# A change to a kernel

A Trainium2 kernel in Tile for eight cores. Each change is traced through the code before it is run; then its result is given, and at the end why.

## The inputs

From the reference program:

~~~python
D_MODEL = 1024
BATCH = 1
SEQ = 512
DEPTH = 2
N_A_LAYERS = DEPTH // 2
N_B_LAYERS = DEPTH - N_A_LAYERS
GDN_HEADS = 8
GDN_DK = 128
GDN_DV = 128
D_QK = GDN_HEADS * GDN_DK
D_VA = GDN_HEADS * GDN_DV
GDN_CONV_CH = 2 * D_QK + D_VA
GDN_IN = 2 * D_QK + 2 * D_VA + 2 * GDN_HEADS
CONV_WIDTH = 4
CHUNK = 64
MLA_HEADS = 8
Q_LORA = 512
KV_LORA = 256
D_NOPE = 128
D_ROPE = 64
D_V = 128
ROPE_THETA = 10000.0
Q_BLOCK = 128
N_EXPERTS = 64
TOP_K = 8
N_GROUPS = 8
TOPK_GROUPS = 4
D_EXPERT = 256
D_SHARED = 256
ROUTED_SCALE = 2.5
EXPERT_BLOCK = 128
DN_ALPHA = (2 * DEPTH) ** 0.25
DN_BETA = (8 * DEPTH) ** -0.25
EPS = 1e-6
LN_EPS = 1e-5
F32 = jnp.float32
kernel_name = 'yoco_gdn_mla_moe_deepnorm'
~~~

The reference program's inputs, by name, type and shape, before any split over the cores:

~~~text
x: bfloat16 [1, 512, 1024]
a_w_in: bfloat16 [1, 1024, 4112]
a_conv_w: bfloat16 [1, 4, 3072]
a_A_log: bfloat16 [1, 8]
a_dt_bias: bfloat16 [1, 8]
a_onorm_w: bfloat16 [1, 128]
a_w_out: bfloat16 [1, 1024, 1024]
b_w_dq: bfloat16 [1, 1024, 512]
b_qnorm_w: bfloat16 [1, 512]
b_w_uq: bfloat16 [1, 512, 1536]
b_w_o: bfloat16 [1, 1024, 1024]
kv_w_dkv: bfloat16 [1024, 320]
kv_norm_w: bfloat16 [256]
kv_w_ukv: bfloat16 [256, 2048]
ln1_g: bfloat16 [2, 1024]
ln1_b: bfloat16 [2, 1024]
ln2_g: bfloat16 [2, 1024]
ln2_b: bfloat16 [2, 1024]
moe_w_router: bfloat16 [2, 1024, 64]
moe_router_bias: bfloat16 [2, 64]
moe_w_gate: bfloat16 [2, 64, 1024, 256]
moe_w_up: bfloat16 [2, 64, 1024, 256]
moe_w_down: bfloat16 [2, 64, 256, 1024]
moe_ws_gate: bfloat16 [2, 1024, 256]
moe_ws_up: bfloat16 [2, 1024, 256]
moe_ws_down: bfloat16 [2, 256, 1024]
~~~

## The kernel

This version passes the check below. Parts that the changes do not touch are left out, as marked.

~~~python
import ml_dtypes
import numpy as np
from concourse import mybir
import concourse.bass as bass
from concourse.kernels.custom_comms.mesh import (
    tile_mesh_allgather_device,
    tile_mesh_alltoall_device,
)
AXES = ("core_a", "core_b", "hbm")
GROUPS = [list(range(8))]
DT = mybir.dt
BF, F16, F32 = DT.bfloat16, DT.float16, DT.float32
Alu = mybir.AluOpType
AF = mybir.ActivationFunctionType
AX = mybir.AxisListType
ALPHA = 4.0 ** 0.25
EPS = 1e-6
LN_EPS = 1e-5
NEG = -1e30
NBUF = 6
CAPS = (96, 112)
AHEAD = ({0: ((5, "u"), (5, "d")), 1: ((6, "g"), (6, "u")), 2: ((6, "d"),), 3: ((7, "g"),), 4: ((7, "u"),)},
         {0: ((5, "u"), (5, "d")), 2: ((6, "g"), (6, "u")), 3: ((6, "d"),), 4: ((7, "g"),), 5: ((7, "u"),)})
def input_shard_spec():
    return {
        "a_A_log": (None, AXES),
        "a_dt_bias": (None, AXES),
        "b_w_uq": (None, None, AXES),
        "kv_w_ukv": (None, AXES),
        "moe_w_gate": (None, AXES, None, None),
        "moe_w_up": (None, AXES, None, None),
        "moe_w_down": (None, AXES, None, None),
    }
def _mask_pack():
    p = np.arange(128)
    j, i = p[:, None], p[None, :]
    m_eq = np.where(i >= j, 0.0, NEG)
    m_el = np.where(i > j, 0.0, NEG)
    m_ca = np.where(i <= j, 0.0, NEG)
    lv = []
    for l in range(7):
        b = 1 << l
        lv.append(-((j // (2 * b) == i // (2 * b)) & ((j // b) % 2 == 0) & ((i // b) % 2 == 1)).astype(np.float32))
    return np.concatenate([m_ca, m_eq, m_el] + lv, 1).astype(ml_dtypes.bfloat16)
def _sel_pack():
    p = np.arange(24)
    sel = [np.repeat((p % 8 == n)[:, None].astype(np.float32), 128, 1) for n in range(8)]
    return np.concatenate(sel + [-t for t in sel[4:]], 1).astype(ml_dtypes.bfloat16)
def _parity_pack():
    p, r = np.arange(128)[:, None], np.arange(8)[None, :]
    return np.where(p // 64 == r % 2, 2.5, 0.0).astype(np.float32)
def _rope_pack():
    inv = 1.0 / (10000.0 ** (np.arange(0, 64, 2, dtype=np.float32) / 64))
    ang = (np.arange(512, dtype=np.float32)[:, None] * inv[None, :]).astype(np.float32)
    cos, sin = np.cos(ang).T, np.sin(ang).T
    return np.concatenate([cos, cos, -sin, sin], 0).astype(np.float32)
def kernel(tc, ins, outs):
    nc = tc.nc
    V, S, G, T, D = nc.vector, nc.scalar, nc.gpsimd, nc.tensor, nc.sync
    pid_d = nc.sync.partition_id()
    pid_v = nc.vector.partition_id()
    pid_g = nc.gpsimd.partition_id()
    def bc(ap, shape):
        return ap.to_broadcast(shape)
    def wview(t):
        return t.rearrange("(k p) c -> p k c", p=128)
    with tc.sbuf_pool(name="main", bufs=1) as pool, tc.psum_pool(name="ps", bufs=4) as psum:
        uid = [0]
        SYNC = mybir.DependencyInfo(mybir.DependencyClass.Sync, mybir.DependencyReason.DATA)
        def load(out, in_, after=None, **kw):
            i = D.dma_start(out=out, in_=in_, **kw)
            if after is not None:
                tc.add_manual_dep(i.ins, after.ins.name, SYNC, reason="keep bulk loads off the exchanges")
            return i
        def sb(shape, dt, name):
            return pool.tile(shape, dt, name=name)
        one_tag = [False]
        def ps(shape=(128, 512), dt=F32, tag=None):
            uid[0] += 1
            tag = tag or ("ps" if one_tag[0] else ("ps", "pp", "pq", "pp")[uid[0] % 4])
            return psum.tile(list(shape), dt, name="ps%d" % uid[0], tag=tag, bufs=4 if tag == "pp" else 2)
        def warm(n, after=None, rhs=None):
            w = ps(tag="pp")
            for i in range(n):
                mm = T.matmul(w[:], lhsT=id_bf[:], rhs=lvm[:, 0:4, :] if rhs is None else rhs, start=True, stop=True)
                if i == 0 and after is not None:
                    tc.add_manual_dep(mm.ins, after.ins.name, SYNC, reason="PE clock")
        S.preload_act_table_set("natural_log_exp_and_others")
        x_tok = pool.tile([128, 4, 1024], BF, name="x_tok", tag="xa")
# ... lines 90 to 93 left out
        wq = pool.tile([128, 8, 4, 128], BF, name="w_in_qkvz", tag="yr")
        def load_w(n):
            D.dma_start(out=wq[:, :, n, :], in_=w_in[:, :, bass.ds(pid_d * 128 + n * 1024, 128)])
# ... lines 97 to 123 left out
        w_out = pool.tile([128, 8, 1024], BF, name="w_out", tag="wo")
        D.dma_start(out=w_out[:], in_=wview(ins["a_w_out"][0]))
        lnrow = sb([70, 128], BF, "lnrow")
        for n, nm in enumerate(["ln1_g", "ln1_b", "ln2_g", "ln2_b"]):
# ... lines 128 to 131 left out
        def load_shared(l, after=None):
            o = moe_w[l]
            o["router"] = pool.tile([128, 8, 64], BF, name="w_router%d" % l, tag="router")
            load(o["router"][:], wview(ins["moe_w_router"][l]), after)
            o["rbias"] = pool.tile([128, 64], BF, name="rbias%d" % l)
            load(o["rbias"][:], ins["moe_router_bias"][l:l + 1, :].to_broadcast([128, 64]), after)
            o["sg"] = pool.tile([128, 8, 256], BF, name="sg%d" % l, tag="sg")
            o["su"] = pool.tile([128, 8, 256], BF, name="su%d" % l, tag="su")
            o["sd"] = pool.tile([128, 2, 1024], BF, name="sd%d" % l, tag="sd")
# ... lines 141 to 144 left out
        def load_gu(l, e, after=None, after_u=None):
            gu = pool.tile([128, 8, 512], BF, name="gu%d_%d" % (e, l), tag="wgu", bufs=NBUF)
            load(gu[:, :, 0:256], wview(ins["moe_w_gate"][l, e]), after)
            load(gu[:, :, 256:512], wview(ins["moe_w_up"][l, e]), after_u or after)
            moe_w[l]["gu", e] = gu
        def load_part(l, part, after=None):
            e, w = part
            if w == "d":
                load_wd(l, e, after)
                return
            if w == "g":
                moe_w[l]["gu", e] = pool.tile([128, 8, 512], BF, name="gu%d_%d" % (e, l), tag="wgu", bufs=NBUF)
            gu = moe_w[l]["gu", e]
            if w == "g":
                load(gu[:, :, 0:256], wview(ins["moe_w_gate"][l, e]), after)
            else:
                load(gu[:, :, 256:512], wview(ins["moe_w_up"][l, e]), after)
        def load_wd(l, e, after=None):
            wd = pool.tile([128, 2, 1024], BF, name="wd%d_%d" % (e, l), tag="wd", bufs=NBUF)
            load(wd[:], wview(ins["moe_w_down"][l, e]), after)
            moe_w[l]["d", e] = wd
        def load_experts(l, es, after=None):
            for e in es:
                load_gu(l, e, after)
                load_wd(l, e, after)
# ... lines 170 to 220 left out
        xds = [nc.dram_tensor("xdram%d" % l, [512, 1024], F16) for l in range(2)]
        ydram = [nc.dram_tensor("ydram%s" % t, [640, 1024], F16) for t in "ab"]
# ... lines 223 to 230 left out
        def zero_fill(after):
            for t in range(2):
                for a in range(1, 5):
                    load(ydram[t][a * 128:(a + 1) * 128, :], zer[:], after)
        stage = [tc.sbuf_pool(name="gdn", bufs=1)]
        cur = [stage[0].__enter__()]
        def sb(shape, dt, name):
            return cur[0].tile(shape, dt, name=name)
        def next_stage(nm):
            stage[0].__exit__(None, None, None)
            stage[0] = tc.sbuf_pool(name=nm, bufs=1)
            cur[0] = stage[0].__enter__()
        man = tc.manual_schedule(engines={mybir.EngineType.Activation, mybir.EngineType.PE, mybir.EngineType.DVE})
        man.__enter__()
# ... lines 245 to 251 left out
        def proj_mm(n, p, ks):
            for k in ks:
                T.matmul(p[:], lhsT=wq[:, k, n, :], rhs=xT[:, k, :], start=(k == 0), stop=(k == 7))
        def conv_in(n, p):
            pr = cur[0].tile([128, 516], F16, name="proj%d" % n, tag="proj", bufs=2)
            G.memset(pr[:, 0:3], 0.0)
            V.tensor_copy(pr[:, 3:515], p[:])
            return pr
        def conv(n, pr, tag=None, p2=None, ws=range(4)):
            p2 = p2 or ps(tag=tag)
            for w in ws:
                T.matmul(p2[:], lhsT=diag[:, n, w, :], rhs=pr[:, w:w + 512], start=(w == 0), stop=(w == 3))
            return p2
        def act_silu(n, p2):
            o = sb([128, 512], F16, "qkv%d" % n)
            S.activation(o[:], p2[:], AF.Silu)
            return o
# ... lines 269 to 323 left out
        sqk = cur[0].tile([128, 512], BF, name="sqk", tag="sq")
# ... lines 325 to 327 left out
        CLR, CKD, CGL, CB = 0, 1, 2, 3
# ... lines 329 to 334 left out
        pEL, pEQ, pRQ = ps(), ps(), ps()
        mbc = lambda n: bc(msk_bf[:, n:n + 1, :], [128, 4, 128])
        T.matmul(pEL[:], lhsT=id_bf[:], rhs=mbc(1), start=True, stop=False)
        for c in range(4):
# ... lines 339 to 351 left out
        rn = cur[0].tile([128, 2, 512], F32, name="rn")
# ... lines 353 to 357 left out
        EL = sb([128, 512], F16, "EL")
        EQ = sb([128, 512], F16, "EQ")
        RQ = sb([128, 512], F16, "RQ")
# ... lines 361 to 367 left out
        LT = sb([128, 4, 128], F16, "LT")
# ... lines 369 to 373 left out
        ltall = pool.tile([128, 7, 4, 128], F16, name="ltall", tag="xa")
        lts = []
        def level_mask(l, eng):
            t = ltall[:, l]
            eng.tensor_tensor(t, LT[:], bc(lvm[:, l:l + 1, :], [128, 4, 128]), op=Alu.mult)
            lts.append(t)
        level_mask(0, V)
# ... lines 381 to 389 left out
        def snap(dst, src, l, q, nm, eng):
            t = cur[0].tile([128, 2, 128], F16, name="%s_%d_%d" % (nm, l, q), tag="%s%d" % (nm, q), bufs=2)
            (S.copy if eng is S else eng.tensor_copy)(t[:], src[:])
            dst[q] = t
        for q, h_ in enumerate(halves):
# ... lines 395 to 402 left out
        def z_part(c):
            for k in range(8):
                T.matmul(hold("z", [128, 4, 128])[:, c, :], lhsT=xT[:, k, c * 128:(c + 1) * 128], rhs=wq[:, k, 3, :],
                         start=(k == 0), stop=(k == 7))
        def fill(l, end):
            if l in (2, 4):
                z_part(l - 2 + end)
                if (l, end) == (4, 1):
                    T.matmul(hold("nq")[:], lhsT=one_bf[:], rhs=sqq[:], start=True, stop=True)
            elif l == 3 and end == 0:
                held["vc"] = conv(2, pr2, tag="pq", ws=(0, 1))
            elif l == 3:
# ... lines 415 to 449 left out
        sqq = cur[0].tile([128, 512], BF, name="sqq", tag="sq")
# ... lines 451 to 453 left out
        def hold(nm, shape=(128, 512), dt=F32):
            if nm not in held:
                held[nm] = ps(shape, dt, tag="pq")
            return held[nm]
# ... lines 458 to 460 left out
        kw = pool.tile([128, 4, 128], F16, name="kw", tag="hhi", bufs=2)
        kd = pool.tile([128, 4, 128], F16, name="kd", tag="hhi", bufs=2)
        vb = pool.tile([128, 4, 128], F16, name="vb", tag="hlo", bufs=2)
        attnT = pool.tile([128, 512], F16, name="attnT", tag="hlo", bufs=2)
        eb = lambda n: bc(ecol[:, n, :].unsqueeze(2), [128, 4, 128])
        for l in range(1, 7):
            M1 = [None, None]
            for q in range(2):
                pm = ps([128, 2, 128], tag="ps")
                for i in range(2):
                    T.matmul(pm[:, i, :], lhsT=lts[l][:, q * 2 + i, :], rhs=Tm[q][:, i, :], start=True, stop=True)
                snap(M1, pm, l, q, "M1", S if q and l not in (2, 5) else V)
            fill(l, 0)
            if l in (2, 6):
                side_work(2 if l == 2 else 5)
            for q in range(2):
# ... lines 477 to 483 left out
                if l < 6:
                    snap(Tm, pT_[q], l, q, "Tm", S if l not in (1, 5) else V)
                snap(A, pA[q], l, q, "Am", V if (q == 0 or l < 6) else S)
            fill(l, 1)
            if l not in (2, 5):
                side_work(l)
        one_tag[0] = False
        plr = ps([128, 70], BF)
        T.transpose(plr[:], lnrow[:], id_bf[0:70, 0:70])
        lnpq = pool.tile([128, 70], F32, name="lnpq")
        V.tensor_copy(lnpq[:], plr[:])
        hT = pool.tile([128, 8, 64], F32, name="hT_x", tag="h", bufs=2)
# ... lines 496 to 508 left out
        vn0 = cur[0].tile([128, 128], F16, name="vn0", tag="vn", bufs=2)
        V.tensor_copy(vn0[:], pu[:, 0, :])
        V.tensor_copy(u[:, 1:4, :], pu[:, 1:4, :])
        ogT = pool.tile([128, 512], F16, name="ogT", tag="oT")
# ... lines 513 to 517 left out
        def put_og(c):
            pT = ps([128, 128], F16)
            T.transpose(pT[:], og[:, c, :], id_h[:])
            return S.copy(ogT[:, c * 128:(c + 1) * 128], pT[:])
        pos = []
        def mul_og(c):
            V.scalar_tensor_tensor(og[:, c, :], pos[c][:], rstd[:, c:c + 1], zs[:, c, :], op0=Alu.mult, op1=Alu.mult)
        for c in range(4):
            cs = slice(c * 128, (c + 1) * 128)
            vn = vn0 if c == 0 else cur[0].tile([128, 128], F16, name="vn%d" % c, tag="vn", bufs=2)
# ... lines 528 to 538 left out
            if c < 3:
                S16n = cur[0].tile([128, 128], F16, name="S16_%d" % c, tag="S16_", bufs=2)
                S32n = cur[0].tile([128, 128], F32, name="S32_%d" % c, tag="S32_", bufs=2)
# ... lines 542 to 548 left out
                        put_og(c - 2)
                    V.scalar_tensor_tensor(S32n[:], S32[:], ecol[:, CGL, c:c + 1], pS[:], op0=Alu.mult, op1=Alu.add)
                S16, S32 = S16n, S32n
            else:
                mul_og(2)
                put_og(1)
            S.activation(sq_j[:], po[:], AF.Square, accum_out=ssq[:, c:c + 1])
            S.activation(rstd[:, c:c + 1], ssq[:, c:c + 1], AF.Ln, scale=1.0 / 128, bias=epsc[:, 0:1])
            S.activation(rstd[:, c:c + 1], rstd[:, c:c + 1], AF.Exp, scale=-0.5)
            pos.append(po)
            warm(2 if c == 3 else 1)
        mul_og(3)
        put_og(2)
        warm(1)
        got_a = put_og(3)
        warm(4)
        def exchange_heads(oT, nm):
            rec = pool.tile([128, 8, 64], F16, name="rec_" + nm, tag="rec")
            tile_mesh_alltoall_device(tc, rec[:], oT[:].rearrange("p (s t) -> p s t", s=8), "R p S t -> S p R t",
                                      replica_groups=GROUPS)
            return rec
        def out_proj(rec, w):
            p = ps([128, 8, 64])
            for d in range(8):
                for h in range(8):
                    T.matmul(p[:, d, :], lhsT=w[:, h, d * 128:(d + 1) * 128], rhs=rec[:, h, :],
                             start=(h == 0), stop=(h == 7))
            return p
        def layer_norm(h_prev, p, which, l, nm):
            yh = [cur[0].tile([128, 4, 64], F32, name="y32%d%s" % (q, nm), tag="yh%d" % q) for q in range(2)]
            y16 = [cur[0].tile([128, 4, 64], F16, name="y16%d%s" % (q, nm), tag="y16%d" % q) for q in range(2)]
            ysq = cur[0].tile([128, 8, 64], BF, name="ysq" + nm, tag="ysq")
            st = ps([128, 2, 64])
            for q in range(2):
                hs = slice(q * 4, q * 4 + 4)
                V.scalar_tensor_tensor(yh[q][:], h_prev[:, hs, :], ALPHA, p[:, hs, :], op0=Alu.mult, op1=Alu.add)
                S.activation(ysq[:, hs, :], yh[q][:], AF.Square)
                (V if q else G).tensor_copy(y16[q][:], yh[q][:])
            for d in range(8):
                T.matmul(st[:, 0, :], lhsT=mean_h[:], rhs=y16[d // 4][:, d % 4, :], start=(d == 0), stop=(d == 7))
            for d in range(8):
                T.matmul(st[:, 1, :], lhsT=mean_bf[:], rhs=ysq[:, d, :], start=(d == 0), stop=(d == 7))
            warm(6 if l and which == 0 else 9)
            mu = st[:, 0, :]
            m2 = sb([128, 64], F32, "m2" + nm)
            S.activation(m2[:], mu, AF.Square)
            var = sb([128, 64], F32, "var" + nm)
            rs = sb([128, 64], F32, "rs" + nm)
            hb = [sb([128, 4, 64], BF, "hb%d" % q) for q in range(2)] if which and l else None
            h = pool.tile([128, 8, 64], F32, name="h" + nm, tag="h", bufs=2)
            hi = pool.tile([128, 8, 64], F16, name="hhi" + nm, tag="hhi", bufs=2)
            lo = pool.tile([128, 8, 64], F16, name="hlo" + nm, tag="hlo", bufs=2)
            halves = (slice(0, 4), slice(4, 8))
            b3 = lambda t: bc(t.unsqueeze(1), [128, 4, 64])
            w3 = lambda n, hs: bc(lnp[:, n, l, hs].unsqueeze(2), [128, 4, 64])
            for q in (1, 0):
                V.tensor_tensor(yh[q][:], yh[q][:], b3(mu), op=Alu.subtract)
                if q == 1:
                    V.tensor_tensor(var[:], st[:, 1, :], m2[:], op=Alu.subtract)
            S.activation(rs[:], var[:], AF.Ln, bias=epsc[:, 1:2])
            S.activation(rs[:], rs[:], AF.Exp, scale=-0.5)
            if which == 0:
                S.preload_act_table_set("sigmoid_and_others")
            for q, hs in enumerate(halves):
                (G if q else V).tensor_tensor(yh[q][:], yh[q][:], w3(2 * which, hs), op=Alu.mult)
            for q in range(2):
                V.tensor_tensor(yh[q][:], yh[q][:], b3(rs[:]), op=Alu.mult)
            if which and l:
                for q, hs in enumerate(halves):
                    V.tensor_tensor(hb[q][:], yh[q][:], w3(2 * which + 1, hs), op=Alu.add)
                return hb, None, None
            for q, hs in enumerate(halves):
                V.tensor_tensor(h[:, hs, :], yh[q][:], w3(2 * which + 1, hs), op=Alu.add)
                S.copy(hi[:, hs, :], h[:, hs, :])
            for hs in halves:
                V.tensor_tensor(lo[:, hs, :], h[:, hs, :], hi[:, hs, :], op=Alu.subtract)
            return h, hi, lo
        def moe(l, h, hi, lo):
            W = moe_w[l]
            nm = "m%d" % l
            CAP = CAPS[l]
            MAXP = -(-512 // CAP)
            got_x, idx_i, hu_i = [], [], []
            pxs = [ps([64, 4, 128], F16) for _ in range(2)]
            for d in range(8):
                T.transpose(pxs[d // 4][:, d % 4, :], hi[:, d, :], id_h[:])
            xs = sb([64, 1024], F16, "xs" + nm)
            for q in range(2):
                (V.tensor_copy if q else S.copy)(xs[:, q * 512:(q + 1) * 512], pxs[q][:].rearrange("p a b -> p (a b)"))
            xdram = xds[l]
            grec = sb([128, 8, 8], F16, "grec" + nm)
            block = tc.collective(replica_groups=GROUPS, shared_outs=[xdram[:, :], grec[:]], sems=2)
            cc = block.__enter__()
            x_inc = cc.remote_dma_broadcast_einops(xdram[:, :], xs[:], remote_sem=cc.sems[0],
                                                   repeat="R p f -> S (R p) f")
            pl = ps([128, 64])
            for half in range(2):
                n = 0
                for src in (hi, lo):
                    for d in range(8):
                        T.matmul(pl[half * 64:half * 64 + 64, :], lhsT=src[:, d, :], rhs=W["router"][:, d, :],
                                 start=(n == 0), stop=(n == 15), tile_position=(0, half * 64))
                        n += 1
            sc = sb([128, 64], F32, "sc" + nm)
            S.activation(sc[:], pl[:], AF.Sigmoid)
            S.preload_act_table_set("silu_and_others")
            bi = sb([128, 64], F32, "bi" + nm)
            V.tensor_tensor(bi[:], sc[:], W["rbias"][:], op=Alu.add)
            m8 = sb([128, 8, 8], F32, "m8" + nm)
            for g in range(8):
                V.max(m8[:, g, :], bi[:, g * 8:(g + 1) * 8])
            gs = sb([128, 8], F32, "gs" + nm)
            V.tensor_tensor(gs[:], m8[:, :, 0], m8[:, :, 1], op=Alu.add)
            gm = sb([128, 8], F32, "gm" + nm)
            V.max(gm[:], gs[:])
            gk = sb([128, 8], F32, "gk" + nm)
            V.tensor_scalar(gk[:], gs[:], gm[:, 3:4], 1.0, op0=Alu.is_ge, op1=Alu.subtract)
            mb = sb([128, 8, 8], F32, "mb" + nm)
            V.scalar_tensor_tensor(mb[:], bc(gk[:].unsqueeze(2), [128, 8, 8]), 1e30, bi[:].rearrange("p (g e) -> p g e", g=8),
                                   op0=Alu.mult, op1=Alu.add)
            t8 = sb([128, 8], F32, "t8" + nm)
            V.max(t8[:], mb[:].rearrange("p g e -> p (g e)"))
            wt = sb([128, 64], F32, "wt" + nm)
            ws = sb([128, 1], F32, "ws" + nm)
            V.scalar_tensor_tensor(wt[:], mb[:].rearrange("p g e -> p (g e)"), t8[:, 7:8], sc[:], op0=Alu.is_ge, op1=Alu.mult,
                                   accum_out=ws[:])
            V.tensor_scalar(ws[:], ws[:], 1e-20, None, op0=Alu.add)
            V.reciprocal(ws[:], ws[:])
            gate = sb([128, 64], F16, "gate" + nm)
            got_w = V.tensor_scalar(gate[:], wt[:], ws[:, 0:1], parc[:, 0:1], op0=Alu.mult, op1=Alu.mult)
            g_inc = cc.remote_dma_broadcast_einops(grec[:], gate[:].rearrange("p (s e) -> p s e", s=8),
                                                   remote_sem=cc.sems[1], rearrange="R p S e -> S p R e")
            cc.wait_inc(cc.sems[0], x_inc, acquire=[xdram[:, :]])
            cc.wait_inc(cc.sems[1], g_inc, acquire=[grec[:]])
            block.__exit__(None, None, None)
            pgu = ps([128, 4, 64])
            for m in range(4):
                w = W["sg"] if m < 2 else W["su"]
                for d in range(8):
                    T.matmul(pgu[:, m, :], lhsT=w[:, d, (m % 2) * 128:(m % 2 + 1) * 128], rhs=hi[:, d, :],
                             start=(d == 0), stop=(d == 7))
            sgl = sb([128, 2, 64], F32, "sgl" + nm)
            S.activation(sgl[:], pgu[:, 0:2, :], AF.Silu)
            hs = sb([128, 2, 64], F16, "hs" + nm)
            sul = sb([128, 2, 64], F32, "sul" + nm)
            S.copy(sul[:], pgu[:, 2:4, :])
            G.tensor_tensor(hs[:], sgl[:], sul[:], op=Alu.mult)
            psh = ps([128, 8, 64])
            for d in range(8):
                for m in range(2):
                    T.matmul(psh[:, d, :], lhsT=W["sd"][:, m, d * 128:(d + 1) * 128], rhs=hs[:, m, :],
                             start=(m == 0), stop=(m == 1))
            warm(2)
            res = sb([128, 8, 64], F32, "res" + nm)
            S.activation(res[:], psh[:], AF.Copy, scale=1.0 / ALPHA)
            G.tensor_tensor(res[:], res[:], h[:], op=Alu.add)
            if l:
                G.tensor_tensor(res[:], res[:], ysum[:], op=Alu.subtract)
            if l:
                slu = [[sb([128, 2, CAP], F16, "slu%d%d" % (i, j)) for j in range(2)] for i in range(2)]
                for t in slu[0] + slu[1]:
                    G.memset(t[:], 0.0)
            tg = sb([128, 4, 8, 2], F16, "tg" + nm)
            G.tensor_copy(tg[:, :, :, 0], bc(tokid[:].unsqueeze(2), [128, 4, 8]))
            g4 = grec[:].rearrange("p (c two) e -> p c two e", two=2)
            sel2 = sb([128, 8, 8], F16, "sel2" + nm)
            V.tensor_scalar(sel2[:], grec[:], 0.0, None, op0=Alu.is_gt)
            s4 = sel2[:].rearrange("p (c two) e -> p c two e", two=2)
            got_g = V.tensor_tensor(tg[:, :, :, 1], g4[:, :, 0, :], g4[:, :, 1, :], op=Alu.add)
            load_part(l, (3, "d"), got_w)
            load_part(l, (4, "g"), got_g)
            sel = sb([128, 4, 8], F16, "sel" + nm)
            V.tensor_scalar(sel[:], tg[:, :, :, 1], 0.0, None, op0=Alu.is_gt)
            ppos = ps([128, 4, 8])
            for t in range(2):
                T.matmul(ppos[:], lhsT=tri_h[:], rhs=s4[:, :, t, :], start=(t == 0), stop=False)
            for c in range(3):
                for t in range(2):
                    T.matmul(ppos[:, c + 1:4, :], lhsT=one_h[:], rhs=bc(s4[:, c:c + 1, t, :], [128, 3 - c, 8]),
                             start=False, stop=(c == 2 and t == 1))
            warm(2)
            posm = sb([128, 4, 8], F32, "posm" + nm)
            V.scalar_tensor_tensor(posm[:], ppos[:], 1.0, sel[:], op0=Alu.add, op1=Alu.mult)
            idx = sb([128, 8], DT.int32, "idx" + nm)
            idg = sb([128, 8], DT.int32, "idg" + nm)
            wsl = sb([128, 8], F32, "wsl" + nm)
            pixs = [ps([128, 8, 2]) for _ in range(2)]
            Xg = []
            Pm = {}
            def gather(ix, suffix):
                xg = cur[0].tile([CAP, 1024], F16, name="xg%s%s" % (suffix, nm), tag="xg", bufs=6 if l else 7)
                G.indirect_dma_start(out=xg[:], out_offset=None, in_=xdram[:, :],
                                     in_offset=bass.IndirectOffsetOnAxis(ap=ix, axis=0))
                return xg
            def slots(px, ig, ix, ws_):
                V.tensor_scalar(ig, px[:, 0:1], -128.0, 0.0, op0=Alu.add, op1=Alu.max)
                V.tensor_scalar(ix, px[:, 0:1], prow[0:CAP, 0:1], None, op0=Alu.max)
                return V.tensor_copy(ws_, px[:, 1:2])
            def look_p(e):
                Pm[e] = cur[0].tile([128, 4, CAP], F16, name="P%d%s" % (e, nm), tag="P", bufs=2)
                for c in range(4):
                    V.tensor_scalar(Pm[e][:, c, :], iota1[:, 0:CAP], posm[:, c, e:e + 1], None, op0=Alu.is_equal)
            def look_m(e):
                for c in range(4):
                    T.matmul(pixs[e % 2][0:CAP, e, :], lhsT=Pm[e][:, c, :], rhs=tg[:, c, e, :], start=(c == 0), stop=(c == 3))
            def look_i(e):
                idx_i.append(slots(pixs[e % 2][0:CAP, e, :], idg[0:CAP, e:e + 1], idx[0:CAP, e:e + 1], wsl[0:CAP, e:e + 1]))
                Xg.append(gather(idg[0:CAP, e:e + 1], "%d" % e))
            man_moe = tc.manual_schedule(engines={mybir.EngineType.PE, mybir.EngineType.DVE, mybir.EngineType.Pool})
            man_moe.__enter__()
            pcnt = ps([128, 8])
            for e in range(5):
                look_p(e)
                look_m(e)
                if e == 0:
                    for c in range(4):
                        T.matmul(pcnt[0:1, :], lhsT=one_h[:, 0:1], rhs=sel[:, c, :], start=(c == 0), stop=(c == 3))
                else:
                    if e < 4:
                        warm(2)
                    look_i(e - 1)
                if e == 2:
                    load_part(l, (4, "u"), idx_i[-1])
                    ncl = counts[l]
                    V.tensor_scalar(ncl[:], pcnt[0:1, :], 1.0, float(CAP), op0=Alu.max, op1=Alu.min)
                    npass = sb([1, 9], F32, "npass" + nm)
                    V.tensor_scalar(npass[:, 0:8], pcnt[0:1, :], float(CAP), None, op0=Alu.is_gt)
            yrec = pool.tile([128, 8, 1024], F16, name="yrec" + nm, tag="xa")
            def send():
                with tc.collective(replica_groups=GROUPS, shared_outs=[yrec[0:64], yrec[64:128]], sems=1) as cc:
                    n = 0
                    for t in range(2):
                        n += cc.remote_dma_broadcast_einops(yrec[t * 64:t * 64 + 64], ydram[t][128:640, :], remote_sem=cc.sems[0],
                                                            rearrange="R (S p) f -> S p R f")
                        if t == 0:
                            tc.add_manual_dep(cc.last_trigger.ins, pause.ins.name, SYNC, reason="last rows first")
                    cc.wait_inc(cc.sems[0], n, acquire=[yrec[0:64], yrec[64:128]])
            def dyn(ap, e, eng=T):
                return ap.shape_from_register(eng.shape_register(e))
            def ex_regs(e):
                for eng in (T, S):
                    n_e = eng.value_load(ncl[0:1, e:e + 1], min_val=1, max_val=CAP)
                    eng.move_shape([eng.shape_register(e)], [[(1, n_e)] if eng is T else [(1, n_e), (CAP, 2)]])
            def ex_in(xg, sfx):
                xt = [cur[0].tile([128, 4, CAP], BF if l else F16, name="xt%s%d%s" % (sfx, i, nm), tag="xt%d" % i, bufs=2)
                      for i in range(2)]
                for half in range(2):
                    p = ps([128, 4, CAP], F16)
                    for d in range(4):
                        c0 = (half * 4 + d) * 128
                        got_x.append(T.transpose(p[:, d, :], xg[:, c0:c0 + 128], id_h[0:CAP, 0:CAP]))
                    (S.copy if half else V.tensor_copy)(xt[half][:], p[:])
                return xt
            def ex_gu(e, gu, xt, sfx):
                p = ps([128, 4, CAP])
                cut = (lambda ap, eng=T: dyn(ap, e, eng)) if l and e is not None else (lambda ap, eng=T: ap)
                for m in range(4):
                    for d in range(8):
                        T.matmul(cut(p[:, m, :]), lhsT=gu[:, d, m * 128:(m + 1) * 128],
                                 rhs=cut(xt[d // 4][:, d % 4, :]), start=(d == 0), stop=(d == 7))
                if l and e is not None:
                    g, u = slu[e % 2]
                    S.activation(cut(g[:], S), cut(p[:, 0:2, :], S), AF.Silu)
                    S.activation(cut(u[:], S), cut(p[:, 2:4, :], S), AF.Copy)
                    return g[:], u[:]
                g = cur[0].tile([128, 2, CAP], F32, name="sl%s%s" % (sfx, nm), tag="sl", bufs=2)
                S.activation(g[:], p[:, 0:2, :], AF.Silu)
                return g[:], p[:, 2:4, :]
            def ex_hu(g, u, sfx):
                t = cur[0].tile([128, 2, CAP], F16, name="hu%s%s" % (sfx, nm), tag="hu", bufs=2)
                hu_i.append(V.tensor_tensor(t[:], g, u, op=Alu.mult))
                return t
            def ex_dn(hu, wd, ix, ws_, table, sfx):
                Y = cur[0].tile([CAP, 1024], F16, name="Y%s%s" % (sfx, nm), tag="Y", bufs=4)
                for hh in range(2):
                    p = ps()
                    for m in range(2):
                        T.matmul(p[0:CAP, :], lhsT=hu[:, m, :], rhs=wd[:, m, hh * 512:(hh + 1) * 512],
                                 start=(m == 0), stop=(m == 1))
                    if hh:
                        done = S.activation(Y[:, 512:1024], p[0:CAP, :], AF.Copy, scale=ws_)
                    else:
                        V.tensor_scalar(Y[:, 0:512], p[0:CAP, :], ws_, None, op0=Alu.mult)
                return done, G.indirect_dma_start(out=ydram[table][:, :], in_=Y[:], in_offset=None, compute_op=Alu.add,
                                                  out_offset=bass.IndirectOffsetOnAxis(ap=ix, axis=0))
            def ex_out(e):
                return ex_dn(hu[e], W["d", e], idx[0:CAP, e:e + 1], wsl[0:CAP, e:e + 1], e % 2, "%d" % e)
            xt, hu = {}, {}
            xt[0] = ex_in(Xg[0], "0")
            for part in ((4, "d"), (5, "g")):
                load_part(l, part, got_x[0])
            if l:
                ex_regs(0)
            warm(1)
            look_i(4)
            for e in range(8):
                if e < 3:
                    look_p(5 + e)
                gu_ps = ex_gu(e, W["gu", e], xt[e], "%d" % e)
                if e < 3:
                    look_m(5 + e)
                if e + 1 < 8:
                    xt[e + 1] = ex_in(Xg[e + 1], "%d" % (e + 1))
                hu[e] = ex_hu(*gu_ps, "%d" % e)
                if e < 3:
                    look_i(5 + e)
                for part in AHEAD[l].get(e, ()):
                    load_part(l, part, hu_i[-1] if l and e else got_x[-1])
                if e > 0:
                    out_i = ex_out(e - 1)[0]
                if e == 5:
                    load_part(l, (7, "d"), out_i if l else hu_i[-1])
                if l and e + 1 < 8:
                    ex_regs(e + 1)
            last = ex_out(7)
            pause = G.memset(zer[:, 0:512], 0.0)
            man_moe.__exit__(None, None, None)
            pcnt = ps([128, 8])
            for c in range(4):
                T.matmul(pcnt[0:1, :], lhsT=one_h[:, 0:1], rhs=sel[:, c, :], start=(c == 0), stop=(c == 3))
            for k in range(2, MAXP):
                V.scalar_tensor_tensor(npass[:, 0:8], pcnt[0:1, :], float(CAP * k), npass[:, 0:8],
                                       op0=Alu.is_gt, op1=Alu.add)
            V.reduce_max(npass[:, 8:9], npass[:, 0:8], axis=AX.X)
            npi = sb([1, 9], DT.int32, "npi" + nm)
            V.tensor_copy(npi[:], npass[:])
            most = nc.values_load(npi[0:1, 8:9], min_val=0, max_val=MAXP - 1)
            with tc.If(most > 0):
                with tc.For_i(0, 8, 1) as ev:
                    n_e = nc.values_load(npi[0:1, bass.ds(ev, 1)], min_val=0, max_val=MAXP - 1)
                    with tc.For_i(0, n_e, 1):
                        pv = posm[:, :, bass.ds(ev, 1)]
                        V.tensor_scalar(pv, pv, -float(CAP), None, op0=Alu.add)
                        posf = cur[0].tile([128, 4], F32, name="posf" + nm, tag="posf")
                        V.tensor_copy(posf[:].unsqueeze(2), pv)
                        tgf = cur[0].tile([128, 4, 2], F16, name="tgf" + nm, tag="tgf")
                        V.tensor_copy(tgf[:].unsqueeze(2), tg[:, :, bass.ds(ev, 1), :])
                        guf = pool.tile([128, 8, 512], BF, name="guf_%d" % l, tag="yr")
                        wdf = pool.tile([128, 2, 1024], BF, name="wdf_%d" % l, tag="rec2")
                        for nmw, dst in (("moe_w_gate", guf[:, :, 0:256]), ("moe_w_up", guf[:, :, 256:512]), ("moe_w_down", wdf[:])):
                            load(dst, ins[nmw][l, bass.ds(ev, 1)].rearrange("o (k p) c -> p (o k) c", p=128))
                        Pf = cur[0].tile([128, 4, CAP], F16, name="Pf" + nm, tag="P", bufs=2)
                        for c in range(4):
                            V.tensor_scalar(Pf[:, c, :], iota1[:, 0:CAP], posf[:, c:c + 1], None, op0=Alu.is_equal)
                        pixf = ps([128, 2])
                        for c in range(4):
                            T.matmul(pixf[0:CAP, :], lhsT=Pf[:, c, :], rhs=tgf[:, c, :], start=(c == 0), stop=(c == 3))
                        idgf = cur[0].tile([CAP, 1], DT.int32, name="idgf" + nm, tag="idgf")
                        idxf = cur[0].tile([CAP, 1], DT.int32, name="idxf" + nm, tag="idxf")
                        wsf = cur[0].tile([CAP, 1], F32, name="wslf" + nm, tag="wslf")
                        slots(pixf[0:CAP, :], idgf[:], idxf[:], wsf[:])
                        xf = ex_in(gather(idgf[:], "f"), "f")
                        ex_dn(ex_hu(*ex_gu(None, guf, xf, "f"), "f"), wdf, idxf[:], wsf[:], 1, "f")
            S.preload_act_table_set("natural_log_exp_and_others")
            if l == 0:
                load_latent(last[1])
                load_experts(1, range(1), last[1])
                load_shared(1, last[1])
            warm(15, last[1])
            send()
            pr = ps([128, 8, 64])
            for d in range(8):
                for r in range(8):
                    T.matmul(pr[:, d, :], lhsT=yrec[:, r, d * 128:(d + 1) * 128], rhs=id2h[:],
                             start=(r == 0), stop=(r == 7))
            return res, pr
        ysum = pool.tile([128, 8, 64], F32, name="ysum")
        lat_w = []
        def load_latent(after):
            w_dqkv = pool.tile([128, 8, 832], BF, name="w_dqkv", tag="wo")
            load(w_dqkv[:, :, 0:512], wview(ins["b_w_dq"][0]), after)
            load(w_dqkv[:, :, 512:832], wview(ins["kv_w_dkv"]), after)
            lat_w.append(w_dqkv)
        def ln_after_moe(l, h, hi, lo, nm):
            res, pr = moe(l, h, hi, lo)
            out = layer_norm(res, pr, 1, l, nm)
            if l == 0:
                S.activation(ysum[:], pr[:], AF.Copy, scale=1.0 / ALPHA)
            return out
        rec0 = exchange_heads(ogT, "a")
        next_stage("moe0")
        p0 = out_proj(rec0, w_out)
        zero_fill(got_a)
        load_part(0, (3, "u"), got_a)
        h1, h1h, h1l = layer_norm(hT, p0, 0, 0, "a")
        h2, h2h, h2l = ln_after_moe(0, h1, h1h, h1l, "b")
        next_stage("mla")
        man.__exit__(None, None, None)
        man = tc.manual_schedule(engines={mybir.EngineType.Activation, mybir.EngineType.PE, mybir.EngineType.DVE})
        man.__enter__()
        w_dq, w_dkv = lat_w[0][:, :, 0:512], lat_w[0][:, :, 512:832]
        lat = [sb([128, 7, 64], F16, "lat%d" % i) for i in range(2)]
        rloc = sb([128, 64], F32, "rloc")
        G.tensor_copy(rloc[:], rope[:, bass.ds(pid_g * 64, 64)])
        wsw = sb([128, 4, 128], BF, "wsw")
        G.tensor_copy(wsw[:, :, 0:64], w_uq[:, :, 128:192])
        G.tensor_copy(wsw[:, :, 64:96], w_uq[:, :, 160:192])
        G.tensor_copy(wsw[:, :, 96:128], w_uq[:, :, 128:160])
        wkr = sb([128, 8, 128], BF, "wkr")
        G.tensor_copy(wkr[:, :, 0:64], w_dkv[:, :, 256:320])
        G.tensor_copy(wkr[:, :, 64:96], w_dkv[:, :, 288:320])
        G.tensor_copy(wkr[:, :, 96:128], w_dkv[:, :, 256:288])
        pc = ps([128, 6, 64], tag="pp")
        pkr = ps([128, 64], tag="ps")
        for m in range(6):
            for si, src in enumerate((h2h, h2l)):
                for d in range(8):
                    lw = w_dq[:, d, m * 128:(m + 1) * 128] if m < 4 else w_dkv[:, d, (m - 4) * 128:(m - 3) * 128]
                    T.matmul(pc[:, m, :], lhsT=lw, rhs=src[:, d, :], start=(si == 0 and d == 0), stop=(si == 1 and d == 7))
        for n, (si, d) in enumerate((si, d) for si in range(2) for d in range(8)):
            T.matmul(pkr[:], lhsT=wkr[:, d, :], rhs=(h2h, h2l)[si][:, d, :], start=(n == 0), stop=(n == 15))
        lsq = sb([128, 6, 64], BF, "lsq")
        S.activation(lsq[:], pc[:], AF.Square)
        pst = ps([128, 2, 64], tag="pq")
        for m in range(4):
            T.matmul(pst[:, 0, :], lhsT=half_bf[:], rhs=lsq[:, m, :], start=(m == 0), stop=(m == 3))
        for m in range(2):
            T.matmul(pst[:, 1, :], lhsT=one_bf[:], rhs=lsq[:, 4 + m, :], start=(m == 0), stop=(m == 1))
        krm = sb([128, 64], F32, "krm")
        V.tensor_tensor(krm[:], pkr[:], rloc[:], op=Alu.mult)
        lc = sb([128, 6, 64], F32, "lc")
        V.tensor_tensor(lc[:], pc[:], bc(qn.unsqueeze(2), [128, 6, 64]), op=Alu.mult)
        pkd = ps([128, 64], tag="ps")
        T.matmul(pkd[:], lhsT=dupf[:], rhs=krm[:], start=True, stop=True)
        warm(4)
        lrs = sb([128, 2, 64], F32, "lrs")
        S.activation(lrs[:], pst[:], AF.Ln, scale=1.0 / 256, bias=epsc[:, 0:1])
        S.activation(lrs[:], lrs[:], AF.Exp, scale=-0.5)
        S.copy(lat[0][:, 6, :], pkd[:])
        for dst in (lat[0], lc):
            V.tensor_tensor(dst[:, 0:4, :], lc[:, 0:4, :], bc(lrs[:, 0:1, :], [128, 4, 64]), op=Alu.mult)
            V.tensor_tensor(dst[:, 4:6, :], lc[:, 4:6, :], bc(lrs[:, 1:2, :], [128, 2, 64]), op=Alu.mult)
        V.tensor_tensor(lat[1][:, 6, :], pkd[:], lat[0][:, 6, :], op=Alu.subtract)
        lall = [pool.tile([128, 8, 7, 64], F16, name="lall%d" % i, tag=("xa", "yr")[i]) for i in range(2)]
        warm(4, V.tensor_tensor(lat[1][:, 0:6, :], lc[:], lat[0][:, 0:6, :], op=Alu.subtract))
        with tc.collective(replica_groups=GROUPS, shared_outs=[lall[0][:], lall[1][:]], sems=2) as cc:
            incs = [cc.remote_dma_broadcast_einops(lall[i][:], lat[i][:], remote_sem=cc.sems[i],
                                                   repeat="R p k t -> S p R k t") for i in range(2)]
            for i in range(2):
                cc.wait_inc(cc.sems[i], incs[i], acquire=[lall[i][:]])
        blocks = (3, 2, 1, 0)
        pkn, pq, pqr = (ps(tag="pp") for _ in range(3))
        pvv = ps([128, 4, 128], tag="pp")
        sc_ps = {i: ps(tag="pq" if i % 2 else "ps") for i in blocks}
        for i in blocks:
            T.matmul(sc_ps[i][:, 0:(i + 1) * 128], lhsT=id_bf[:], rhs=caus[:, (3 - i) * 128:512], start=True, stop=False)
        got_lat = None
        for part in range(2):
            la = lall[part]
            for k in range(4):
                i_ = T.matmul(pqr[:], lhsT=wsw[:, k, :], rhs=la[:, :, k, :], start=(part + k == 0), stop=(part + k == 4))
                got_lat = got_lat or i_
            for k in range(2):
                T.matmul(pkn[:], lhsT=w_ukv[:, k, 0:128], rhs=la[:, :, 4 + k, :], start=(part + k == 0), stop=(part + k == 2))
            for k in range(4):
                T.matmul(pq[:], lhsT=w_uq[:, k, 0:128], rhs=la[:, :, k, :], start=(part + k == 0), stop=(part + k == 4))
        w_o = pool.tile([128, 8, 1024], BF, name="w_o", tag="wo")
        load(w_o[:], wview(ins["b_w_o"][0]), got_lat)
        load(moe_w[1]["sd"][:], wview(ins["moe_ws_down"][1]), got_lat)
        load_gu(1, 1, got_lat)
        qh = [[sb([128, 512], F16, "qh%d%d" % (a, b)) for b in range(2)] for a in range(2)]
        kh = [sb([128, 512], F16, "kh%d" % b) for b in range(2)]
        qr32 = sb([128, 512], F32, "qr32")
        SCALE = 192.0 ** -0.5
        V.scalar_tensor_tensor(qr32[:], pqr[:], SCALE, rope[:], op0=Alu.mult, op1=Alu.mult)
        S.copy(qh[1][0][:], qr32[:])
        V.tensor_copy(kh[0][:], pkn[:])
        V.tensor_tensor(qh[1][1][:], qr32[:], qh[1][0][:], op=Alu.subtract)
        S.activation(qh[0][0][:], pq[:], AF.Copy, scale=SCALE)
        V.tensor_tensor(kh[1][:], pkn[:], kh[0][:], op=Alu.subtract)
        V.scalar_tensor_tensor(qh[0][1][:], pq[:], SCALE, qh[0][0][:], op0=Alu.mult, op1=Alu.subtract)
        khr = lambda part, b, nk: kh[b][:, 0:nk] if part == 0 else lall[b][:, 0:nk // 64, 6, :]
        oT = pool.tile([128, 512], F16, name="oT", tag="oT")
        mxs, pes, sms, pns = {}, {}, {}, {}
        for part in (1, 0):
            for i in blocks:
                nk = (i + 1) * 128
                qs = slice(i * 128, (i + 1) * 128)
                for n, (a, b) in enumerate(((0, 0), (0, 1), (1, 0))):
                    T.matmul(sc_ps[i][:, 0:nk], lhsT=qh[part][a][:, qs], rhs=khr(part, b, nk), start=False,
                             stop=(part == 0 and n == 2))
        for r in range(8):
            po = 64 * (r % 2)
# ... lines 1032 to 1035 left out
        def soft_m(i):
            mxs[i] = sb([128, 1], F32, "mx%d" % i)
            V.reduce_max(mxs[i][:], sc_ps[i][:, 0:(i + 1) * 128], axis=AX.X, negate=True)
        def soft_e(i):
            nk = (i + 1) * 128
            pes[i] = cur[0].tile([128, 512], F32, name="pe%d" % i, tag="pe", bufs=2)
            sms[i] = sb([128, 2], F32, "sm%d" % i)
            S.activation(pes[i][:, 0:nk], sc_ps[i][:, 0:nk], AF.Exp, bias=mxs[i][:], accum_out=sms[i][:, 0:1])
        def soft_n(i):
            nk = (i + 1) * 128
            V.reciprocal(sms[i][:, 1:2], sms[i][:, 0:1])
            pns[i] = cur[0].tile([128, 512], F16, name="pn%d" % i, tag="pn", bufs=2)
            V.tensor_scalar(pns[i][:, 0:nk], pes[i][:, 0:nk], sms[i][:, 1:2], None, op0=Alu.mult)
        def soft_b(i):
            pt = ps([128, 4, 128], F16, tag="pp")
            for c in range(i + 1):
                T.transpose(pt[:, c, :], pns[i][:, c * 128:(c + 1) * 128], id_h[:])
            pTs = cur[0].tile([128, 4, 128], F16, name="pTs%d" % i, tag="pTs", bufs=2)
            S.copy(pTs[:, 0:i + 1, :], pt[:, 0:i + 1, :])
            pns[i] = pTs
        def soft_c(i):
            po = ps([128, 128], tag="pp")
            for c in range(i + 1):
                T.matmul(po[:], lhsT=vtk[:, c, :], rhs=pns[i][:, c, :], start=(c == 0), stop=(c == i))
            return V.tensor_copy(oT[:, i * 128:(i + 1) * 128], po[:])
# ... lines 1061 to 1090 left out
        of = [pool.tile([64, 512], BF, name="of%d" % q, tag="hhi", bufs=2) for q in range(2)]
        oall = [pool.tile([64, 8, 512], BF, name="oall%d" % q, tag=("xa", "yr")[q]) for q in range(2)]
# ... lines 1093 to 1108 left out
~~~

## The check

Each version is built for the chip and then run in the instruction-level simulator with its race detector on. The run must end, and the outputs must be finite and agree with the reference within bounds. A version can fail by a data race, a semaphore race, a deadlock, NaN or inf, wrong values, a read of memory that it has not written, or a refusal by the build. The simulator fills memory that was never written with NaN and refuses most reads of bytes that still belong to an earlier tile. Tile gives a tile its slot at its first write; tiles of one tag take their slots in the order in which the code first writes them, while other ready work may be reordered; a deadlock over slots is found when the kernel is built.

## Change 1, to the kernel above

~~~diff
--- before.py
+++ after.py
@@ -702,9 +702,9 @@
             res = sb([128, 8, 64], F32, "res" + nm)
             S.activation(res[:], psh[:], AF.Copy, scale=1.0 / ALPHA)
             G.tensor_tensor(res[:], res[:], h[:], op=Alu.add)
-            if l:
+            if True:
                 G.tensor_tensor(res[:], res[:], ysum[:], op=Alu.subtract)
-            if l:
+            if True:
                 slu = [[sb([128, 2, CAP], F16, "slu%d%d" % (i, j)) for j in range(2)] for i in range(2)]
                 for t in slu[0] + slu[1]:
                     G.memset(t[:], 0.0)
@@ -790,7 +790,7 @@
                     n_e = eng.value_load(ncl[0:1, e:e + 1], min_val=1, max_val=CAP)
                     eng.move_shape([eng.shape_register(e)], [[(1, n_e)] if eng is T else [(1, n_e), (CAP, 2)]])
             def ex_in(xg, sfx):
-                xt = [cur[0].tile([128, 4, CAP], BF if l else F16, name="xt%s%d%s" % (sfx, i, nm), tag="xt%d" % i, bufs=2)
+                xt = [cur[0].tile([128, 4, CAP], BF, name="xt%s%d%s" % (sfx, i, nm), tag="xt%d" % i, bufs=2)
                       for i in range(2)]
                 for half in range(2):
                     p = ps([128, 4, CAP], F16)
@@ -801,12 +801,12 @@
                 return xt
             def ex_gu(e, gu, xt, sfx):
                 p = ps([128, 4, CAP])
-                cut = (lambda ap, eng=T: dyn(ap, e, eng)) if l and e is not None else (lambda ap, eng=T: ap)
+                cut = (lambda ap, eng=T: dyn(ap, e, eng)) if e is not None else (lambda ap, eng=T: ap)
                 for m in range(4):
                     for d in range(8):
                         T.matmul(cut(p[:, m, :]), lhsT=gu[:, d, m * 128:(m + 1) * 128],
                                  rhs=cut(xt[d // 4][:, d % 4, :]), start=(d == 0), stop=(d == 7))
-                if l and e is not None:
+                if e is not None:
                     g, u = slu[e % 2]
                     S.activation(cut(g[:], S), cut(p[:, 0:2, :], S), AF.Silu)
                     S.activation(cut(u[:], S), cut(p[:, 2:4, :], S), AF.Copy)
@@ -837,8 +837,7 @@
             xt[0] = ex_in(Xg[0], "0")
             for part in ((4, "d"), (5, "g")):
                 load_part(l, part, got_x[0])
-            if l:
-                ex_regs(0)
+            ex_regs(0)
             warm(1)
             look_i(4)
             for e in range(8):
@@ -858,7 +857,7 @@
                     out_i = ex_out(e - 1)[0]
                 if e == 5:
                     load_part(l, (7, "d"), out_i if l else hu_i[-1])
-                if l and e + 1 < 8:
+                if e + 1 < 8:
                     ex_regs(e + 1)
             last = ex_out(7)
             pause = G.memset(zer[:, 0:512], 0.0)
~~~

### Trace

1. The hunks in diff order.
   - Hunk 1a: `if l:` becomes `if True:` before `G.tensor_tensor(res[:], res[:], ysum[:], op=Alu.subtract)`. It touches `res` and `ysum`, both [128, 8, 64] F32, on GpSimd.
   - Hunk 1b: four `slu` tiles [128, 2, CAP] F16 with their memsets are now made in both layers (CAP 96 and 112).
   - Hunk 2: `xt` becomes BF in layer 0 also (tags `xt0`, `xt1`, bufs=2).
   - Hunk 3: `ex_gu` cuts its matmul and ACTIVATE patterns with shape registers in layer 0, and returns `slu` halves instead of an `sl` tile and a PSUM half.
   - Hunks 4 and 5: `ex_regs(0)` and `ex_regs(e + 1)` run in layer 0, reading `ncl`.

2. Hunk 1a: does `ysum` hold a value when layer 0 subtracts it?
   - As a Python name it exists. `ysum = pool.tile([128, 8, 64], F32, name="ysum")` stands after `def moe`, but before `ln_after_moe(0, ...)` is called, so the closure finds it. That line only names the tile and writes nothing.
   - The one printed writer is in `ln_after_moe`: `if l == 0: S.activation(ysum[:], pr[:], AF.Copy, scale=1.0 / ALPHA)`. It follows `res, pr = moe(l, h, hi, lo)` and `layer_norm(res, pr, 1, l, nm)`.
   - First trip, l = 0: `moe(0, ...)` traces `psh`, then `res` = `psh` / ALPHA, then `res` += `h`, then `res` -= `ysum`. No write of `ysum` has been traced.
   - Second trip, l = 1: the write from layer 0 has been traced, so the read there has its producer.

3. Could an unprinted line write it first? The tile is created just after `moe`. From there to the first call everything is printed: `lat_w`, `load_latent`, `ln_after_moe`, `rec0 = exchange_heads(...)`, `next_stage("moe0")`, `out_proj`, `zero_fill(got_a)`, `load_part`, and `layer_norm(hT, p0, 0, 0, "a")`. `zero_fill` writes `ydram` from `zer`. In SBUF, `layer_norm` writes `yh`, `y16`, `ysq`, `m2`, `var`, `rs`, `h`, `hi` and `lo`. The left-out lines before the creation cannot use this tile object, and those after `ln_after_moe(0, ...)` come too late. So nothing supplies the bytes.

4. Could scheduling put the layer 0 ACTIVATE ahead of the subtraction? The ACTIVATE reads `pr`, which is built from `yrec` after `send()`, and the exchange carries the expert outputs. In traced order the subtraction is a read followed later by a write, so any dependence recorded makes the write follow the read. Even the reverse order would not be the old layer 0 arithmetic. Since a tile gets its slot at its first write, the subtraction names a tile with no slot and no written bytes. This is a read of never-written memory on every schedule.

5. What would the value be, if the read were let through? The simulator's fill is NaN, so `res` would become NaN in all 8 × 64 columns. `layer_norm(res, pr, 1, 0, "b")` computes `yh` from `h_prev` = `res`, so NaN would reach the mean, `h2` and layer 1. The symptom further on would be NaN, but its source is the unwritten read.

6. Hunk 1b: are the `slu` tiles written before use, and do they fit? `G.memset(t[:], 0.0)` covers all four, each in full. Each is 2 × 96 × 2 = 384 bytes per partition in layer 0, 1536 bytes together. The growth is small and the full total cannot be formed. Their names carry no `nm`, but layer 0 takes them in stage "moe0", and `next_stage("mla")` closes that pool before layer 1. Nothing fails here.

7. Hunk 2: is a BF `xt` legal? `T.transpose(p[:, d, :], xg[:, c0:c0 + 128], id_h[...])` still has an F16 PSUM output. Only the copies `(S.copy if half else V.tensor_copy)(xt[half][:], p[:])` change, to a BF destination in SBUF of the same 2-byte width. The matmul then takes BF `gu` against BF `xt`. Layer 0's expert inputs lose three mantissa bits, which can move values a little ahead of layer 1's router; whether it would cross the bounds is not decidable from the page. No new hardware refusal appears.

8. Hunk 3: does cutting leave unwritten PSUM to be read? For n_e = 1 the matmul writes one column of `p[:, m, :]`, and the ACTIVATE reads `cut(p[:, 0:2, :], S)` with shape [(1, n_e), (CAP, 2)]: one column in each of two rows of stride CAP = 96, exactly those written. For n_e = 96 all columns are covered. `p` is 4 × 96 × 4 = 1536 bytes, inside one 2 KiB bank. `ex_hu` multiplies the full `slu` tiles. Columns beyond n_e hold the memset zero or an expert two back's finite values.
   - Do stale columns do harm? Slots at or past the count have no token in `Pm`, so `px[:, 1:2]` is 0, `wsl` is 0, and `ex_dn` scales those rows by `ws_` = 0. The product of finite values is 0, so the accumulate adds nothing.
   - Both operands of `ex_hu` are now SBUF F16, starting at partition 0. The fault of two inputs in different quadrants does not arise.

9. Hunks 4 and 5: is `ncl` ready for `ex_regs(0)`? `V.tensor_scalar(ncl[:], pcnt[0:1, :], 1.0, float(CAP), op0=Alu.max, op1=Alu.min)` runs at e == 2 of the lookup loop for both layers, clamping to 1..96. The loads come after that loop. `pcnt` was filled at e == 0. The type and size of `counts[0]` are in a left-out line, so that part is not decided here. The last trip, e = 7, skips `ex_regs`, and register e is set one trip before `ex_gu(e, ...)`.

10. The `sl` tag still has a writer in layer 0 through `ex_gu(None, ...)` in the overflow loop, where `e is not None` is false and the full path runs. No wait was removed by the diff.

11. Weighing: steps 2 to 4 give a certain fault on the first pass through layer 0. The subtraction reads `ysum` before its only write, whose source does not yet exist. The possible loss of accuracy from step 7 comes later and is uncertain. NaN in step 5 is the same fault's consequence. The forecast is a failure by a read of never-written memory.

Verdict before the run: it reads memory that it has not written, or goes out of bounds (chance of passing: 2 in 100).

### Result

The version read memory that it had not written, or went out of bounds.

~~~text
concourse.bass_interp.WorkerFailure: Worker process crashed during simulation: 1 (exit code 1), 2 (exit code 1), 3 (exit code 1), 4 (exit code 1), 5 (exit code 1)
Worker 1 raised RuntimeError: Attempt to read data for sbuf tensor ysum_842 (id: 152) accessed memory that's uninitialized
(The other workers' errors are in this exception's `raised`, and on stderr.)
~~~

## Trying a fix

Step 2 found this fault: worker 1's `ysum_842` (id 152) is the `ysum` that layer 0 subtracts from `res` before its only printed write. The first `if True:` set it off; layer 0 has no earlier sum to subtract, so that guard must be `if l:` again.

~~~diff
--- before.py
+++ after.py
@@ -703,5 +703,5 @@
             S.activation(res[:], psh[:], AF.Copy, scale=1.0 / ALPHA)
             G.tensor_tensor(res[:], res[:], h[:], op=Alu.add)
-            if True:
+            if l:
                 G.tensor_tensor(res[:], res[:], ysum[:], op=Alu.subtract)
             if True:
~~~

Layer 0 no longer reads `ysum`, and layer 1 reads it after its write. The failing version was built, so 1536 bytes of `slu` fit, and the patch allocates nothing. Cut reads match cut writes, and memsets cover the rest. The remaining risk is accuracy: the BF `xt` in layer 0 drops three mantissa bits ahead of layer 1's router, where a near tie could choose another expert. Chance of passing: 66 in 100.

The patched version passed the check.

The pass confirms that the unwritten read was the only fault the check meets, and that the BF `xt` stays within its bounds on these inputs; the patched version was not run on a chip. The patch cures the fault and gives up only layer 0's subtraction. Zeroing `ysum` before `ln_after_moe(0, ...)` would be another place to mend, keeping that line; it was not run. No run tested the other hunks one by one.

## Why change 1 failed

The deciding rule is the check's own: a `tensor_tensor` that reads a never-written SBUF tile fails, and `pool.tile(...)` writes nothing. In the kernel before the change, `if l:` kept the subtraction to layer 1, after layer 0's ACTIVATE had written the tile.

A chip would be harmed too: by the code, layer 0 would subtract whatever bytes stood in that SBUF range from `res`, which feeds `layer_norm` and all that follows.

The trace in hindsight. The forecast was right, by the right cause. Steps 2 and 3 decided it.

Step 8 is false where it gives "an expert two back's finite values" as the only alternative to the memset zero: `slu[e % 2]` is shared by all earlier experts of that parity, so a column may date from four or six back. The conclusion stands, since those values are finite too.

The pass of the patched version, which keeps the other edits, settles step 7's doubt about BF `xt` within the bounds and step 9's about `counts[0]`, in the simulator. Step 9 left that open because the line is not printed. Its clamp "to 1..96" for both layers is false for layer 1, where `CAP` is 112; layer 0, the one this change touches, does clamp to 96.

To carry over. When a guard such as `if l:` is removed from a read of state carried between layers, check that the tile's first write is traced before the first layer's read; a `tile()` call writes nothing.
